# A change to a kernel

A Trainium2 kernel in raw Bass. Each change is traced through the code before it is run; then its result is given, and at the end why.

## The inputs

From the reference program:

~~~python
D_MODEL = 1024
BATCH = 1
SEQ = 256
DEPTH = 1
RET_HEADS = 8
RET_HEAD_DIM = 64
RET_WIDTH = RET_HEADS * RET_HEAD_DIM
RET_CHUNK = 128
MLA_HEADS = 8
MLA_NOPE_DIM = 64
MLA_ROPE_DIM = 32
MLA_V_DIM = 64
MLA_Q_RANK = 256
MLA_KV_RANK = 128
MLA_WIDTH = MLA_HEADS * MLA_V_DIM
MIX_WIDTH = RET_WIDTH + MLA_WIDTH
IN_WIDTH = 4 * RET_WIDTH + MLA_Q_RANK + MLA_KV_RANK + MLA_ROPE_DIM
D_FF = 2816
CONV_WIDTH = 3
Q_BLOCK = 128
ROPE_BASE = 10000.0
EPS = 1e-6
DEPTH_2 = 2
GRID_W = 64
CTX_LEN = 256
LN_EPS = 1e-5
HEAD_DIM = 64
N_HEADS_A = D_MODEL // (2 * HEAD_DIM)
V_DIM = 2 * HEAD_DIM
QK_W = N_HEADS_A * 2 * HEAD_DIM
V_W = N_HEADS_A * V_DIM
ATTN_OUT = V_W
ATTN_SCALE = HEAD_DIM ** -0.5
ROPE_AXIS_PAIRS = HEAD_DIM // 4
CHUNK = 128
SGU_GROUPS = 4
SGU_W = D_MODEL // 2
SGU_GC = SGU_W // SGU_GROUPS
AB_IN = 2 * QK_W + V_W + 2 * SGU_W
AB_OUT = ATTN_OUT + SGU_W
AB_SPLITS = [QK_W, 2 * QK_W, 2 * QK_W + V_W, 2 * QK_W + V_W + SGU_W]
POOL_WINDOWS = (2, 4, 8, 16)
P_HEADS = 8
def setup_inputs(seed=0):
    out = dict(first_inputs(seed))
    for name, value in second_inputs(seed + 1).items():
        if name != "x":
            out[name + "_2"] = value
    return out
def setup_inputs(seed=0):
    import zlib
    import numpy as np
    out = dict(_drawn_inputs(seed))
    spreads = {}
    factors = {'ret_gn_w': 21.324,
     'mla_q_norm_w': 8.0,
     'mla_kv_norm_w': 7.782,
     'ffn_norm_w': 3.328,
     'conv_b': 14.672,
     'ada_b_2': 2.952,
     'diff_lam_2': 5.43,
     'diff_norm_g_2': 21.4,
     'sgu_ln_g_2': 23.136,
     'sgu_ln_b_2': 47.829,
     'sgu_b_2': 7.76,
     'pool_scale_2': 4.804}
    for name, (base, spread) in spreads.items():
        noise = np.random.default_rng([zlib.crc32(name.encode()), seed]).standard_normal(out[name].shape)
        drawn = base * np.exp(spread * noise) if base else spread * noise
        out[name] = __import__('jax').numpy.asarray(drawn.astype(out[name].dtype))
    for name, factor in factors.items():
        out[name] = (out[name] * factor).astype(out[name].dtype)
    return out
~~~

## The kernel

This version passes the check below. Parts that the changes do not touch are left out, as marked.

~~~python
import math
import numpy as np
import concourse.bass as bass
from concourse import mybir
F32 = mybir.dt.float32
F32R = mybir.dt.float32r
F16 = mybir.dt.float16
U32 = mybir.dt.uint32
I32 = mybir.dt.int32
ALU = mybir.AluOpType
ACT = mybir.ActivationFunctionType
AX = mybir.AxisListType.X
SLOTS = 5
ASLOTS = 4
# ... lines 15 to 36 left out
T_IN, T_UQ, T_UKV, T_WO, T_UP, T_DN, T_AB, T_ABO = 0, 8, 10, 23, 31, 75, 97, 129
T_PEER = (141, 431)
T_PIN, T_PG, T_PO, T_END = 413, 421, 423, 703
STAGE = ([(T_IN, "in"), (T_UQ, "lat"), (T_UKV + 1, "in"), (T_WO, "wo"), (T_UP, "up"), (T_DN, "dn"), (T_AB, "ab"), (T_ABO, "abo"),
# ... lines 41 to 45 left out
def in_tile(i, p):
    return T_IN + 4 * i + p + (3 if i >= 2 else 0)
def heads(step, *lags):
    return tuple(step - lag if 0 <= step - lag < 8 else None for lag in lags)
# ... lines 50 to 80 left out
def ada_plan():
# ... lines 82 to 84 left out
    places = [("in", n) for n in (5, 7, 13, 14, 19, 20, 21)] + [("wo", 4)]
    places += [("up", 2 * f) for f in (2, 4, 6, 8, 10, 12, 14, 16, 20, 21)]
    places += [("dn", k) for k in range(20)] + [("dn", 8), ("dn", 16)]
    places.sort(key=lambda s: (("in", "wo", "up", "dn").index(s[0]), s[1]))
    places += [("v", 0, 68 + s + s // 5) for s in range(48)] + [("v", 1, 68 + 2 * s) for s in range(8)]
    for s, slot in enumerate(places):
        if s // 8 == 1:
            put("step0", s, *slot)
            put("step1", s, "up", slot[1] + 2)
        else:
            put("step", s, *slot)
    folds = [("wo_end",), ("up", 37), ("dn", 9), ("dn", 15), ("dn_end",)]
# ... lines 97 to 115 left out
class Plan:
    def __init__(self, nc, A, out):
# ... lines 118 to 123 left out
        self.ring = f("ring", [128, SLOTS, 1024])
# ... lines 125 to 143 left out
        self.aring = a("aring", 2048, [128, ASLOTS, 1024])
# ... lines 145 to 197 left out
        self.S = a("S", 0, [128, 128, 256])
# ... lines 199 to 215 left out
        self.vring = a("vring", 7168, [128, ASLOTS, 1024])
# ... lines 217 to 244 left out
        self.ald = [self.line(f"ada{i}_loaded") for i in range(ASLOTS)]
# ... lines 246 to 338 left out
def pe_fold(q, P, slot):
    for kind, i in ADA_PLAN.get(slot, []):
# ... lines 341 to 344 left out
        q.wait_ge(*P.ada_dve.at(("step", 8 * i + 7)))
# ... lines 346 to 348 left out
        if i == 0:
            q.wait_ge(*P.stage("wo")[2].at(("x1", 0, 1)))
        elif i in (9, 10):
            q.wait_ge(*P.stage("peer0")[2].at(("y", 1, 0)))
        if i in (2, 3):
            q.wait_ge(*P.stage("up")[2].at(("conv", 21)))
# ... lines 355 to 367 left out
    return (P.ada_act if ADA_TASK[i][1] in (2, 5) else P.ada_dve).at(("fold", i))
# ... lines 369 to 371 left out
def pe_in(q, P):
# ... lines 373 to 377 left out
    for i, c in enumerate(IN_CHUNK):
        w = 416 if c == 4 else 512
        for p in range(4):
# ... lines 381 to 400 left out
            elif (i, p) == (1, 3):
                pe_up_latents(q, P)
            elif (i, p) == (2, 2):
                pe_mla_queries(q, P)
            elif (i, p) == (2, 3):
                pe_mla_keys(q, P)
            elif i == 3:
                pe_ret_turn(q, P, p)
            elif (i, p) == (4, 3):
# ... lines 410 to 440 left out
def pe_up_latents(q, P):
# ... lines 442 to 452 left out
    sl = pe_take(q, P, T_UKV)
    for c in range(2):
        for tb in range(2):
# ... lines 456 to 458 left out
            t.then_inc(*pe.mark(("mk", c, tb), *([("used", T_UKV)] if c and tb else [])))
# ... lines 460 to 484 left out
def pe_mla_step(q, P, s):
# ... lines 486 to 497 left out
    if nt is not None:
# ... lines 499 to 502 left out
        elif nt < 6:
# ... lines 504 to 516 left out
def pe_ret_turn(q, P, g):
# ... lines 518 to 521 left out
    elif g == 1:
# ... lines 523 to 558 left out
def pe_mla_out(q, P):
    mdve = P.stage("mla")[2]
    pe = P.stage("wo")[0]
# ... lines 562 to 569 left out
def pe_turns(q, P, pe, banks, src, first, slot=None):
# ... lines 571 to 585 left out
def pe_wo(q, P):
    iact = P.stage("in")[1]
    rdve = P.stage("ret")[2]
    pe, act, dve = P.stage("wo")
    for j, halves in [(j, (0, 1)) for j in range(6)] + [(j, (tb,)) for tb in range(2) for j in (6, 7)]:
        c, p = WO_TILE[j]
        n = T_WO + j
# ... lines 593 to 607 left out
def pe_ret_out(q, P):
    rdve = P.stage("ret")[2]
    pe = P.stage("wo")[0]
# ... lines 611 to 617 left out
def pe_up(q, P):
    wpe, wact, wdve = P.stage("wo")
    pe, act, dve = P.stage("up")
# ... lines 621 to 623 left out
    for f in range(22):
        b = P.ps[f % 4]
        for part in range(2):
            n = T_UP + 2 * f + part
            sl = pe_take(q, P, n)
            if part == 0:
                if f >= 4:
                    q.wait_ge(*dve.at(("conv", f - 4)))
                elif f < 2:
# ... lines 633 to 639 left out
            pe_fold(q, P, ("up", 2 * f + part))
DN_BANK = (4, 5, 6, 0)
def pe_down(q, P):
    udve = P.stage("up")[2]
# ... lines 644 to 687 left out
def ab_bank(P, i, z, tb):
# ... lines 689 to 694 left out
    return fold_out(P, 2) if tb else P.stage("up")[2].at(("conv", 18))
def pe_diff_turn(q, P, name, hf):
# ... lines 697 to 699 left out
    for g in (2 * hf, 2 * hf + 1):
        if name == "QT":
            q.wait_ge(*dve.at(("KTc", g)))
        elif hf == 0:
            q.wait_ge(*bact.at(("turn", 2 * g + (1 if name == "KTc" else 5))))
        elif name == "KTc":
# ... lines 706 to 749 left out
def pe_abo(q, P):
# ... lines 751 to 761 left out
    def tile(c, j, halves=(0, 1)):
        n = T_ABO + 6 * c + j
        sl = pe_take(q, P, n)
        for ks in range(2):
# ... lines 766 to 768 left out
            for tb in halves:
                if k == 0 and tb == 0:
                    q.wait_ge(*dact.at(("x", 15, c)))
                elif k == 0:
# ... lines 773 to 807 left out
def pe_pool(q, P):
# ... lines 809 to 833 left out
    for k in range(8):
# ... lines 835 to 839 left out
        elif k in (4, 6):
# ... lines 841 to 878 left out
def act_hi(q, P, n):
    while P.hi_next <= min(n, T_END - 1):
        m = P.hi_next
        P.hi_next += 1
        w = P.src[m].shape[1]
        if m == 0:
            for z in range(2):
                c = slice(512 * z, 512 * z + 512)
                q.wait_ge(*P.line(f"first{z}_loaded").at("first"))
                q.activation(P.spl[:, 0, c], P.ring[:, 0, c], ACT.Copy).then_inc(
                    *P.hi.mark(("first", z), *([0] if z else [])))
            continue
        q.wait_ge(*P.ld[m % SLOTS].at(m))
        if m >= SLOTS:
            q.wait_ge(*P.used(m - SLOTS))
        q.activation(P.spl[:, m % SLOTS, 0:w], P.ring[:, m % SLOTS, 0:w], ACT.Copy).then_inc(*P.hi.mark(m))
def act_gates(q, P, slot):
    for kind, i in ADA_PLAN.get(slot, []):
        l, qn = ADA_TASK[i if kind == "fold" else 0]
        if kind != "fold" or qn not in (2, 5):
            continue
        j = 2 * l + (qn == 5)
        row = P.ada(i)[3][0:1, :]
        banks = [P.ps[b] for b in FOLD_BANK[i]]
        if j:
            q.wait_ge(*P.line(f"gate{j - 1}_stored").at("row"))
        for n in range(2):
            q.wait_ge(*P.ada_pe.at(("gate", i, n)))
            q.activation(row[:, n * 512:(n + 1) * 512], banks[n][0:1, :], ACT.Copy).then_inc(
                *P.ada_act.mark(("row", i, n), *([("fold", i)] if n else [])))
        q.wait_ge(*P.ada_act.at(("row", i, 1)))
        q.dma_start(P.gsc[j:j + 1, :], row).then_inc(*P.line(f"gate{j}_stored").mark("row", by=16))
def act_row(q, P, name, dst, r, w=1024):
    q.dma_start(dst, P.A["rows"][r:r + 1, 0:w].to_broadcast([128, w])).then_inc(
        *P.line(f"{name}_loaded").mark(name, by=16))
def act_ln_rows(q, P, key, l, j):
    gb, lg, lb, yy = P.ln[key]
    r = 2 * l + j
    q.wait_ge(*P.line(f"gate{r}_stored").at("row"))
    q.dma_start(gb[:, :], P.gsc[r:r + 1, :].to_broadcast([128, 1024])).then_inc(
        *P.line(f"{key}_gb_loaded").mark(f"{key}_gb", by=16))
    act_row(q, P, f"{key}_lg", lg[:, :], 1 + 2 * r)
    act_row(q, P, f"{key}_lb", lb[:, :], 2 + 2 * r)
def act_ready_sqrt(q, P, i):
    q.wait_ge(*P.set_dve.at("eps"))
    q.activation(P.none[:, i:i + 1], P.eps1[:, 0:1], ACT.Sqrt).then_inc(*P.line("none").mark())
def act_in(q, P):
    A = P.A
    pe, act, dve = P.stage("in")
    q.dma_start(P.cols[:, 0:NCOLS], A["cols"]).then_inc(*P.line("cols_loaded").mark("cols", by=16))
    q.dma_start(P.posi[:, :], A["pos"]).then_inc(*P.line("pos_loaded").mark("pos", by=16))
    q.dma_start(P.invf[:, :], A["invf"]).then_inc(*P.line("invf_loaded").mark("invf", by=16))
    q.wait_ge(*P.line("cols_loaded").at("cols"))
    q.activation(P.sc_, P.cols[:, COLS["c"]:COLS["c"] + 16], ACT.Silu).then_inc(*act.mark("silu"))
    for k in range(8):
        if k % 2 == 0:
            q.wait_ge(*P.line(f"xT{k // 2}_loaded").at("xT"))
        q.activation(P.hT[:, 0, k, :], P.xTf[:, k, :], ACT.Copy, scale=P.wcol("attn", k)).then_inc(*act.mark(("hT", k)))
        if k in (1, 3, 7):
            act_hi(q, P, (0, 1, 1, 2)[k // 2])
    q.dma_start(P.xr[:, :, :], A["x"].rearrange("(t p) d -> p t d", p=128)).then_inc(
        *P.line("x_loaded").mark("x", by=16))
    for i in range(5):
        for p in range(4):
            n = in_tile(i, p)
            act_hi(q, P, ahead(n))
            if n == 2:
                act_ready_sqrt(q, P, 7)
                act_hi(q, P, 5)
                act_rows(q, P)
            elif n == 3:
                q.wait_ge(*dve.at("ms1"))
                q.activation(P.ss1, P.ss1, ACT.Sqrt).then_inc(*act.mark("sd1"))
                q.wait_ge(*dve.at("rs1"))
            elif (i, p) == (1, 1):
                act_latents(q, P)
            elif (i, p) == (1, 2):
                q.wait_ge(*dve.at("ang"))
                q.activation(P.cs[:, 1, :, :], P.cs[:, 2, :, :], ACT.Sin).then_inc(*act.mark("sin"))
                q.wait_ge(*dve.at("angabs"))
                kk = P.tmpR[:, 0, 0:64].rearrange("p (t f) -> p t f", t=2)
                q.wait_ge(*P.set_dve.at("eps"))
                q.activation(P.cs[:, 0, :, :], kk, ACT.Sin, scale=-1.0, bias=P.eps1[:, 2:3]).then_inc(*act.mark("cos"))
                q.dma_start(P.amask[:, :], A["amask"]).then_inc(*P.line("amask_loaded").mark("amask", by=16))
            elif (i, p) in ((2, 1), (3, 0)):
                r = i - 2
                q.dma_start(P.rmask[:, 4 * r:4 * r + 4, :], A["rmask"][:, 4 * r:4 * r + 4, :]).then_inc(
                    *P.line(f"rmask{r}_loaded").mark("rmask", by=16))
            elif (i, p) == (2, 3):
                act_mla_turned(q, P, "mqT", P.mqT)
            if i == 3:
                q.wait_ge(*P.stage("ret")[0].at(("qkT", p)))
                q.activation(P.qkT[:, 2 * p:2 * p + 2, :].rearrange("p k t -> p (k t)"), P.ps[1][:, :],
# ... lines 972 to 978 stand in the diff
                act_up_latents(q, P)
            elif (i, p) == (2, 3):
                act_mla_turned(q, P, "mkT", P.mkT)
            for s in MLA_STEPS.get((i, p), ()):
                act_mla_turned_back(q, P, s)
            for s in MLA_STEPS.get((i, p), ()):
                act_mla_exp(q, P, s)
            if (i, p) == (4, 1):
                q.activation(P.none[:, 6:7], P.eps1[:, 0:1], ACT.Silu).then_inc(*P.line("none").mark())
def act_rows(q, P):
    act = P.stage("in")[1]
    q.wait_ge(*P.line("x_loaded").at("x"))
    junk = P.ro[:, :, :].rearrange("p t n -> p (t n)")
    for tb in range(2):
        q.activation(junk, P.xr[:, tb, :], ACT.Square, accum_out=P.ss1[:, tb:tb + 1]).then_inc(*act.mark(("sq1", tb)))
        if tb == 0:
            q.wait_ge(*act.at(("sq1", 0)))
def act_in_out(q, P, i, tb):
    pe, act, dve = P.stage("in")
    c, rs = IN_CHUNK[i], P.rs1[:, tb:tb + 1]
    w = 416 if c == 4 else 512
    b = P.ps[2 * (i % 2) + tb][:, 0:w]
    q.wait_ge(*pe.at(("k", i, 7, tb)))
    if c == 3:
        q.activation(P.mixed[:, tb, 0:512], b, ACT.Silu, scale=rs).then_inc(*act.mark(("ev", i, tb)))
    else:
        q.activation(P.P5[:, tb, c * 512:c * 512 + w], b, ACT.Copy, scale=rs).then_inc(*act.mark(("ev", i, tb)))
def act_latents(q, P):
    iact = P.stage("in")[1]
    pe, act, dve = P.stage("lat")
    junk = P.ro[:, :, :].rearrange("p t n -> p (t n)")
    q.wait_ge(*iact.at(("ev", 0, 1)))
    for ss, a, b, name in ((P.ss2, 2048, 2304, "2"), (P.ss3, 2304, 2432, "3")):
        for tb in range(2):
            if (name, tb) != ("2", 0):
                q.wait_ge(*act.now())
            q.activation(junk[:, 0:b - a], P.P5[:, tb, a:b], ACT.Square, accum_out=ss[:, tb:tb + 1]).then_inc(
                *act.mark(("sq" + name, tb)))
    for k in range(3):
        q.wait_ge(*pe.at(("cT", k // 2)))
        q.activation(P.cT[:, 0, k, :], P.ps[4 + k // 2][:, k % 2 * 256:k % 2 * 256 + 256], ACT.Copy,
                     scale=P.wcol("qn", k) if k < 2 else P.wcol("kvn")).then_inc(*act.mark(("cT", k)))
    for ss, name in ((P.ss2, "2"), (P.ss3, "3")):
        q.wait_ge(*dve.at("ms" + name))
        q.activation(ss, ss, ACT.Sqrt).then_inc(*act.mark("sd" + name))
def act_up_latents(q, P):
    pe, act, dve = P.stage("lat")
    act_hi(q, P, T_UKV + 1)
    q.wait_ge(*dve.at("rs2"))
    for i, (lo, hi) in enumerate(((0, 480), (480, 768))):
        for tb in range(2):
            q.wait_ge(*pe.at(("mq", i, tb)))
            q.activation(P.mq[:, tb, lo // 96:hi // 96, :].rearrange("p h d -> p (h d)"),
                         P.ps[4 + 2 * i + tb][:, 0:hi - lo], ACT.Copy, scale=P.rs2[:, tb:tb + 1]).then_inc(
                *act.mark(("mq", i, tb)))
    act_hi(q, P, T_UKV + 2)
    q.wait_ge(*dve.at("rs3"))
    for c in range(2):
        for tb in range(2):
            q.wait_ge(*pe.at(("mk", c, tb)))
            v = P.ps[4 + 2 * c + tb][:, :].rearrange("p (h d) -> p h d", d=128)
            q.activation(P.mk[:, tb, 4 * c:4 * c + 4, 0:64], v[:, :, 0:64], ACT.Copy,
                         scale=P.rs3[:, tb:tb + 1]).then_inc(*act.mark(("mk", c, tb)))
            q.activation(P.mv[:, tb, c * 256:(c + 1) * 256].rearrange("p (h d) -> p h d", d=64), v[:, :, 64:128],
                         ACT.Copy, scale=P.rs3[:, tb:tb + 1]).then_inc(*act.mark(("mv", c, tb)))
def act_mla_turned(q, P, name, dst):
    pe, act, dve = P.stage("mla")
    for g in range(4):
        q.wait_ge(*pe.at((name, g)))
        q.activation(dst[0:96, 2 * g:2 * g + 2, :].rearrange("p k t -> p (k t)"), P.ps[4 + g][0:96, :],
                     ACT.Copy).then_inc(*act.mark((name, g)))
def act_mla_turned_back(q, P, s):
    pe, act, dve = P.stage("mla")
    nt = heads(s, 2)[0]
    if nt is not None:
        q.wait_ge(*pe.at(("turn", nt)))
        if nt >= 2:
            q.wait_ge(*pe.at(("o", nt - 2)))
        q.activation(P.sT[:, nt % 2, :], P.ps[nt % 2 if nt < 6 else 4 + nt % 2][:, 0:384], ACT.Copy).then_inc(
            *act.mark(("pT", nt)))
def act_mla_exp(q, P, s):
    pe, act, dve = P.stage("mla")
    n = heads(s, 0)[0]
    if n is not None:
# ... lines 1063 to 1066 left out
        for t, (a, b) in enumerate(((0, 128), (128, 384))):
            q.activation(e[:, a:b], e[:, a:b], ACT.Exp, bias=mx[:, n, t:t + 1],
                         accum_out=rsu[:, n, t:t + 1]).then_inc(*act.mark(*([("x", n)] if t else [])))
def act_wo(q, P):
    rdve = P.stage("ret")[2]
    pe, act, dve = P.stage("wo")
# ... lines 1073 to 1093 left out
    act_hi(q, P, T_WO + 3)
# ... lines 1095 to 1097 left out
    act_hi(q, P, T_WO + 4)
    q.wait_ge(*rdve.at(("gnb", 1)))
    q.activation(P.vr, P.vr, ACT.Sqrt).then_inc(*ract.mark("gnsd"))
    act_hi(q, P, T_WO + 6)
    turned(0)
    turned(1)
    act_hi(q, P, T_UP)
    squares(0, 0)
    squares(0, 1)
    for tb in range(2):
# ... lines 1108 to 1110 left out
        q.activation(half(P.hn, tb, 0), half(P.xr, tb, 0), ACT.Copy, scale=P.rs4[:, tb:tb + 1]).then_inc(
            *P.line("up_act").mark(("hn", tb, 0)))
        if tb == 0:
            act_hi(q, P, T_UP + 1)
# ... lines 1115 to 1118 left out
def act_consts_ab(q, P):
    A = P.A
    q.wait_ge(*P.stage("wo")[0].at(("turn", 1)))
# ... lines 1122 to 1129 left out
def act_up(q, P):
    wdve = P.stage("wo")[2]
    pe, act, dve = P.stage("up")
# ... lines 1133 to 1138 left out
    act_hi(q, P, T_UP + 1)
    for n in range(24):
        f = n - 1
        if n < 23:
            act_hi(q, P, T_UP + 2 * n + 2)
# ... lines 1144 to 1146 left out
        if 0 <= f < 22:
            q.wait_ge(*pe.at(("used", T_UP + 2 * f + 1)))
            if f >= 2:
                q.wait_ge(*dve.at(("prod", f - 2)))
            for part in range(2):
                ff = f + 22 * part
                q.activation(P.cv[:, f % 2, part * 256:part * 256 + 256],
                             P.ps[f % 4][:, part * 256:part * 256 + 256], ACT.Identity,
                             scale=P.wcol("cw", 88 + ff), bias=P.wcol("cb", ff)).then_inc(
                    *act.mark(*([("ev", f)] if part else [])))
        if n < 22:
            act_hi(q, P, T_UP + 2 * n + 3)
# ... lines 1159 to 1163 left out
def act_down(q, P):
    pe, act, dve = P.stage("dn")
    for k in range(20):
        act_hi(q, P, T_DN + k + 2 + (k == 19))
        act_gates(q, P, ("dn", k))
        if 4 <= k < 20 and k % 2 == 0:
# ... lines 1170 to 1174 left out
            q.activation(x, x, ACT.Identity, scale=P.adx[:, 1, j:j + 1], bias=P.adx[:, 0, j:j + 1]).then_inc(
# ... lines 1176 to 1179 left out
    for tb in range(2):
# ... lines 1181 to 1186 left out
        q.activation(half(P.xr, tb, 0), half(P.xr, tb, 0), ACT.Copy, scale=P.rs5[:, tb:tb + 1]).then_inc(
            *act.mark(("xn", tb, 0)))
        if tb == 0:
            act_hi(q, P, T_AB + 1)
            q.dma_start(P.lamr[:, 0:256], P.A["lam"].to_broadcast([128, 256])).then_inc(
                *P.line("lam_loaded").mark("lam", by=16))
def act_turned(q, pe, act, ps, tmp, scale, shift):
    for k in range(8):
        if k % 2 == 0:
            q.wait_ge(*pe.at(("turn", k // 2)))
        q.activation(tmp[:, k // 2, k % 2 * 256:k % 2 * 256 + 256], ps[k // 2][:, k % 2 * 256:k % 2 * 256 + 256],
                     ACT.Identity, scale=scale[:, k:k + 1], bias=shift[:, k:k + 1]).then_inc(*act.mark(("turn", k)))
def act_ab(q, P):
# ... lines 1200 to 1203 left out
    act_hi(q, P, T_AB + 1)
    for i, c in enumerate(AB_CHUNK):
        for p in range(4):
            act_hi(q, P, T_AB + 4 * i + p + 2)
# ... lines 1208 to 1219 left out
            elif (i, p) == (6, 1):
                q.wait_ge(*pe.at(("c", 5, 1, 1, 7)))
                act_ln_rows(q, P, "abo", 0, 0)
            elif (i, p) == (7, 1):
# ... lines 1224 to 1227 left out
            if p == 3:
                for tb in range(2):
                    if c < 2:
                        d, f = P.Q[:, tb, c * 512:(c + 1) * 512], ACT.Copy
                    elif c < 4:
                        d, f = P.K[:, tb, (c - 2) * 512:(c - 1) * 512], ACT.Copy
                    elif c < 6:
# ... lines 1235 to 1243 left out
def act_diff_step(q, P, s):
    pe, act, dve = P.stage("da")
    n, nm, nt, nv = ab_step(s)
    if n is not None:
        for m in range(2):
# ... lines 1249 to 1251 left out
            q.activation(P.ex(n, m), P.ps[4 + m][:, :], ACT.Exp, bias=P.nm[:, 2 * n + m:2 * n + m + 1],
# ... lines 1253 to 1269 left out
def act_ln(q, P, key, act, dve, first):
    yy = P.ln[key][3][:, :].rearrange("p (t n) -> p t n", t=2)
    act_ready_sqrt(q, P, ("abo", "peer0", "pool", "peer1").index(key) + 2)
    for tb in range(2):
        v = P.lag[:, 2 * tb + 1:2 * tb + 2]
        q.wait_ge(*dve.at(("var", tb)))
        q.activation(v, v, ACT.Sqrt, bias=P.eps1[:, 1:2]).then_inc(*act.mark(("sd", tb)))
        q.wait_ge(*dve.at(("nb", tb)))
        q.activation(half(P.xr, tb, 1), half(yy, tb, 1), ACT.Identity, scale=v, bias=P.lnb[:, tb:tb + 1]).then_inc(
            *act.mark(("ln", tb, 1)))
        if tb == 0:
            act_hi(q, P, first + 1)
def ln_out(act, dve, tb, c):
    return (act if c else dve).at(("ln", tb, c))
def act_abo(q, P):
    pe, act, dve = P.stage("abo")
    def turned(*groups):
        for g in groups:
# ... lines 1288 to 1291 left out
            elif j == 0:
# ... lines 1293 to 1298 left out
    act_hi(q, P, T_ABO + 2)
# ... lines 1300 to 1303 left out
    act_hi(q, P, T_ABO + 3)
# ... lines 1305 to 1307 left out
    act_hi(q, P, T_ABO + 5)
    turned(2, 3)
    act_hi(q, P, T_ABO + 12)
    act_ln(q, P, "abo", act, dve, T_PEER[0])
def act_peer(q, P, l):
    T = T_PEER[l]
    before = P.stage(("abo", "pool")[l])
# ... lines 1315 to 1319 left out
    act_hi(q, P, T + 2)
# ... lines 1321 to 1325 left out
    for f in range(16):
        act_hi(q, P, T + f + 2)
# ... lines 1328 to 1336 left out
    for p in range(32):
        act_hi(q, P, T + 16 + 2 * p + 2)
        if p:
            act_u2(q, P, l, p - 1)
        act_hi(q, P, T + 16 + 2 * p + 3)
# ... lines 1342 to 1347 left out
    for g in range(32):
        act_hi(q, P, T + 16 + 66 + 2 * g)
# ... lines 1350 to 1355 left out
        if g:
            act_hi(q, P, T + 16 + 67 + 2 * g)
        act_u(q, P, l, 31 + g)
    for j in range(128):
# ... lines 1360 to 1364 left out
        act_hi(q, P, T + 144 + min(j + 2, 128 if l == 0 else 127))
# ... lines 1366 to 1374 left out
    else:
        act_ready_sqrt(q, P, 5)
        for tb in (1, 0):
            v = P.lag[:, 2 * tb + 1:2 * tb + 2]
            q.wait_ge(*dve.at(("var", tb)))
            q.activation(v, v, ACT.Sqrt, bias=P.eps1[:, 1:2]).then_inc(*act.mark(("sd", tb)))
def act_u2(q, P, l, p):
# ... lines 1382 to 1386 left out
    elif p == 32:
# ... lines 1388 to 1401 left out
def act_pool(q, P):
# ... lines 1403 to 1410 left out
    for c in range(2):
        for p in range(4):
            act_hi(q, P, T_PIN + 4 * c + p + 2)
# ... lines 1414 to 1416 left out
    act_hi(q, P, T_PO)
    for g in range(4):
# ... lines 1419 to 1423 left out
        if g % 2:
            act_hi(q, P, T_PG + g // 2 + 2)
    act_hi(q, P, T_PO + 8)
# ... lines 1427 to 1441 left out
def dve_ada(q, P, slot):
    for kind, i in ADA_PLAN.get(slot, []):
        if kind != "fold":
            task, k = i // 8, i % 8
            ring, acc, abr, row = P.ada(task)
            q.wait_ge(*P.ald[i % ASLOTS].at(i))
            if i == 0:
                q.wait_ge(*P.stage("in")[1].at("silu"))
            if k == 0:
                q.wait_ge(*P.abl[task % 2].at(task))
                if task:
                    q.wait_ge(*P.ada_pe.at(("fold", ada_reads(task))))
            for z in {"step0": (0,), "step1": (1,)}.get(kind, (0, 1) if ada_two(task) else (0,)):
                if i:
                    q.wait_ge(*P.ada_dve.at(("acc", z, i - 1)))
                a = acc[:, z if ada_two(task) else ada_half(task), :]
                q.scalar_tensor_tensor(
                    out=a, in0=ring[:, i % ASLOTS, :], scalar=P.sc_[:, 8 * z + k:8 * z + k + 1],
                    in1=abr[:, task % 2, :] if k == 0 else a, op0=ALU.mult, op1=ALU.add).then_inc(
                    *P.ada_dve.mark(("acc", z, i), *([] if kind == "step0" else [("acc", 1, i), ("step", i)])))
    if slot[0] not in ("v", "up", "dn"):
        dve_ada_cols(q, P, slot)
def dve_ada_cols(q, P, slot):
    for kind, i in ADA_PLAN.get(slot, []):
        if kind == "fold" and ADA_TASK[i][1] not in (2, 5):
            l, qn = ADA_TASK[i]
            nz = 2 if ada_two(i) else 1
            for z in range(nz):
                q.wait_ge(*P.ada_pe.at(("cols", i, nz - 1)))
                q.tensor_scalar(P.adx[:, qn, :] if z else P.adc[:, l, {0: 0, 1: 1, 3: 2, 4: 3}[qn], :],
                                P.ps[FOLD_BANK[i][0]][:, FOLD_AT[i] + 8 * z:FOLD_AT[i] + 8 * z + 8], 1.0 if qn in (1, 4) else 0.0,
                                None, ALU.add).then_inc(
                    *P.ada_dve.mark(("cols", i, z), *([("fold", i)] if z == nz - 1 else [])))
def dve_rope(q, L, dst, x, hf, cosA, sinA, scr, event):
    heads = x.shape[1]
    cb = bc(cosA.unsqueeze(1), [128, heads, hf])
    sb = bc(sinA.unsqueeze(1), [128, heads, hf])
    t1, t2, t3, t4 = (s[:, 0:heads * hf].rearrange("p (h f) -> p h f", f=hf) for s in scr)
    x1, x2 = x[:, :, 0:hf], x[:, :, hf:2 * hf]
    q.wait_ge(*L.now())
    q.tensor_tensor(t1, x1, cb, ALU.mult).then_inc(*L.mark())
    q.tensor_tensor(t2, x2, sb, ALU.mult).then_inc(*L.mark())
    q.tensor_tensor(t3, x1, sb, ALU.mult).then_inc(*L.mark())
    q.tensor_tensor(t4, x2, cb, ALU.mult).then_inc(*L.mark())
    q.wait_ge(*L.now())
    q.tensor_tensor(dst[:, :, 0:hf], t1, t2, ALU.subtract).then_inc(*L.mark())
    q.tensor_tensor(dst[:, :, hf:2 * hf], t3, t4, ALU.add).then_inc(*L.mark(event))
def dve_rstd(q, L, act, ss, rs, n, sums, name):
    q.wait_ge(*act.at(sums))
    q.tensor_scalar(ss, ss, 1.0 / n, EPS, ALU.mult, ALU.add).then_inc(*L.mark("ms" + name))
    q.wait_ge(*act.at("sd" + name))
    q.reciprocal(rs, ss).then_inc(*L.mark("rs" + name))
def dve_rstd2(q, L, act, ss, rs, n, tb, name):
    w = rs[:, tb:tb + 1]
    q.wait_ge(*act.at(("sq", 1, tb)))
    q.tensor_tensor(w, ss[:, tb:tb + 1], ss[:, 2 + tb:3 + tb], ALU.add).then_inc(*L.mark())
    q.wait_ge(*L.now())
    q.tensor_scalar(w, w, 1.0 / n, EPS, ALU.mult, ALU.add).then_inc(*L.mark(("ms" + name, tb)))
    q.wait_ge(*act.at(("sd" + name, tb)))
    q.reciprocal(w, w).then_inc(*L.mark(("rs" + name, tb)))
def split_lo(q, L, dst, x, scale, *event):
    if scale is None:
        q.tensor_tensor(dst[1], x, dst[0].bitcast(F32), ALU.subtract).then_inc(*L.mark(*event))
    else:
        q.scalar_tensor_tensor(out=dst[1], in0=x, scalar=scale, in1=dst[0].bitcast(F32), op0=ALU.mult,
                               op1=ALU.subtract).then_inc(*L.mark(*event))
def dve_in(q, P):
    pe, act, dve = P.stage("in")
    for i, v in enumerate((EPS, LN_EPS, math.pi / 2, 0.0)):
        q.memset(P.eps1[:, i:i + 1], v).then_inc(*P.set_dve.mark(*(["eps"] if i == 3 else [])))
    q.wait_ge(*P.set_pool.at("iota"))
    q.tensor_copy(P.iot16[:, :], P.iot[:, :]).then_inc(*P.set_dve.mark("iot16"))
    q.wait_ge(*P.line("cols_loaded").at("cols"))
    for k in range(8):
        q.wait_ge(*act.at(("hT", k)))
        split_lo(q, dve, (P.hT[:, 0, k, :], P.hT[:, 1, k, :]), P.xTf[:, k, :], P.wcol("attn", k), ("hT", k))
        if k in (1, 3):
            dve_lo(q, P, k // 2)
    dve_lo(q, P, 2)
    for i in range(5):
        for p in range(4):
            n = in_tile(i, p)
# ... lines 1524 to 1529 stand in the diff
                dve_mla_max(q, P, s)
            if (i, p) == (4, 2):
                dve_mla_out(q, P)
            dve_ada(q, P, ("in", n))
            for s in RET_STEPS.get((i, p), ()):
                dve_ret_mask(q, P, s)
                if s in (5, 6):
                    dve_mixed_lo(q, P, s - 3)
            if n == 3:
                dve_rstd(q, dve, act, P.ss1, P.rs1, 1024, ("sq1", 1), "1")
            elif (i, p) == (1, 1):
                dve_latents(q, P)
            elif (i, p) == (1, 2):
                q.wait_ge(*act.at("cos"))
# ... lines 1544 to 1552 stand in the diff
                x = P.mq[:, p, :, 64:96]
                dve_rope(q, dve, x, x, 16, P.cs[:, 0, p, 0:32:2], P.cs[:, 1, p, 0:32:2],
                         [P.tmpR[:, 2, j * 128:(j + 1) * 128] for j in range(4)], ("mqr", p))
def dve_angles(q, P):
    dve = P.stage("in")[2]
    ang = P.cs[:, 2, :, :]
    kk = P.tmpR[:, 0, 0:64].rearrange("p (t f) -> p t f", t=2)
    q.wait_ge(*P.line("pos_loaded").at("pos"))
    q.tensor_copy(P.posf, P.posi[:, :]).then_inc(*dve.mark())
    q.wait_ge(*P.line("invf_loaded").at("invf"))
    for tb in range(2):
        q.wait_ge(*dve.now())
        q.tensor_scalar(ang[:, tb, :], P.invf[:, :], P.posf[:, tb:tb + 1], None, ALU.mult).then_inc(*dve.mark())
    q.wait_ge(*dve.now())
    q.tensor_scalar(kk, ang, 1.0 / TWO_PI, MAGIC, ALU.mult, ALU.add).then_inc(*dve.mark())
    q.wait_ge(*dve.now())
    q.tensor_scalar(kk, kk, MAGIC, None, ALU.subtract).then_inc(*dve.mark())
    for v in (C1, C2, C3):
        q.wait_ge(*dve.now())
        q.scalar_tensor_tensor(out=ang, in0=kk, scalar=-v, in1=ang, op0=ALU.mult, op1=ALU.add).then_inc(*dve.mark())
    q.wait_ge(*dve.now())
    q.tensor_scalar(ang, ang, 3.1415925, -3.1415925, ALU.min, ALU.max).then_inc(*dve.mark("ang"))
    q.wait_ge(*dve.now())
    q.scalar_tensor_tensor(out=kk, in0=ang, scalar=-1.0, in1=ang, op0=ALU.mult, op1=ALU.max).then_inc(
        *dve.mark("angabs"))
def dve_ret_rope(q, P, z, tb):
    act, dve = P.stage("in")[1:]
    q.wait_ge(*act.at(("ev", 1 + z, tb)))
    v = P.P5[:, tb, 512 * z:512 * z + 512].rearrange("p (h d) -> p h d", d=64)
    dve_rope(q, dve, v, v, 32, P.cs[:, 0, tb, :], P.cs[:, 1, tb, :], [P.tmpR[:, j, 0:256] for j in range(4)],
             ("rope", z, tb))
def dve_key_rope(q, P, tb):
    dve = P.stage("in")[2]
    kpe = P.tmpR[:, 3, 256:288].rearrange("p (a b) -> p a b", b=32)
    dve_rope(q, dve, kpe, P.P5[:, tb, 2432:2464].rearrange("p (a b) -> p a b", b=32), 16, P.cs[:, 0, tb, 0:32:2],
             P.cs[:, 1, tb, 0:32:2], [P.tmpR[:, 3, j * 16:(j + 1) * 16] for j in range(4)], ("kpe", tb))
    q.wait_ge(*dve.now())
    q.tensor_copy(P.mk[:, tb, :, 64:96], bc(kpe, [128, 8, 32])).then_inc(*dve.mark(("mkr", tb)))
def dve_latents(q, P):
    pe, act, dve = P.stage("lat")
    for ss, n, name in ((P.ss2, 256, "2"), (P.ss3, 128, "3")):
        q.wait_ge(*act.at(("sq" + name, 1)))
        q.tensor_scalar(ss, ss, 1.0 / n, EPS, ALU.mult, ALU.add).then_inc(*dve.mark("ms" + name))
    for k in range(3):
        q.wait_ge(*act.at(("cT", max(k, 1))))
        split_lo(q, dve, (P.cT[:, 0, k, :], P.cT[:, 1, k, :]), P.ps[4 + k // 2][:, k % 2 * 256:k % 2 * 256 + 256],
                 P.wcol("qn", k) if k < 2 else P.wcol("kvn"), ("cT", k))
    for ss, rs, name in ((P.ss2, P.rs2, "2"), (P.ss3, P.rs3, "3")):
        q.wait_ge(*act.at("sd" + name))
        q.reciprocal(rs, ss).then_inc(*dve.mark("rs" + name))
def dve_mla_max(q, P, s):
    n = heads(s, 0)[0]
    if n is None:
        return
    pe, act, dve = P.stage("mla")
    mx = P.mx.rearrange("p (h t) -> p h t", t=2)
    e = P.esb[:, n % 3, :]
    q.wait_ge(*pe.at(("s", n)))
    if n == 0:
        q.wait_ge(*P.line("amask_loaded").at("amask"))
    elif n >= 3:
        q.wait_ge(*pe.at(("turn", n - 3)))
    q.scalar_tensor_tensor(out=e, in0=P.ps[4 + n % 2][:, 0:384], scalar=MSC, in1=P.amask[:, :], op0=ALU.mult,
                           op1=ALU.add).then_inc(*dve.mark(("esb", n)))
    q.wait_ge(*dve.now())
    for t, (a, b) in enumerate(((0, 128), (128, 384))):
        q.tensor_reduce(mx[:, n, t:t + 1], e[:, a:b], AX, ALU.max, negate=True).then_inc(
            *dve.mark(*([("mx", n)] if t else [])))
def dve_mla_out(q, P):
    pe, act, dve = P.stage("mla")
    q.wait_ge(*act.at(("x", 7)))
    q.reciprocal(P.rsu, P.rsu).then_inc(*dve.mark())
    q.wait_ge(*dve.now())
    r3 = P.rsu.rearrange("p (h t) -> p h t", t=2)
    q.wait_ge(*pe.at(("o", 7)))
    for tb in range(2):
        q.tensor_tensor(P.mixed[:, tb, 512:1024].rearrange("p (h d) -> p h d", d=64),
                        P.ps[6 + tb][:, :].rearrange("p (h d) -> p h d", d=64), bc(r3[:, :, tb:tb + 1], [128, 8, 64]),
                        ALU.mult).then_inc(*dve.mark(("mix", tb)))
def dve_ret_mask(q, P, s):
# ... lines 1633 to 1675 left out
def dve_mixed_lo(q, P, g):
    pe, act, dve = P.stage("wo")
# ... lines 1678 to 1684 left out
def dve_wo(q, P):
    pe, act, dve = P.stage("wo")
# ... lines 1687 to 1691 left out
    dve_lo(q, P, T_WO + 3)
# ... lines 1693 to 1695 left out
    dve_lo(q, P, T_WO + 4)
    dve_ret_out(q, P)
    dve_lo(q, P, T_WO + 6)
    dve_mixed_lo(q, P, 0)
    dve_mixed_lo(q, P, 1)
    dve_ada(q, P, ("wo", 4))
    dve_lo(q, P, T_WO + 7)
# ... lines 1703 to 1705 left out
    dve_lo(q, P, T_UP)
# ... lines 1707 to 1712 left out
def dve_up(q, P):
    pe, act, dve = P.stage("up")
    dve_lo(q, P, T_UP + 1)
# ... lines 1716 to 1720 left out
    for n in range(24):
        f = n - 1
        if n < 23:
            dve_lo(q, P, T_UP + 2 * n + 2)
# ... lines 1725 to 1737 left out
        if n < 22:
            dve_lo(q, P, T_UP + 2 * n + 3)
            for part in range(2):
                dve_ada(q, P, ("up", 2 * n + part))
                dve_ada_cols(q, P, ("up", 2 * n + part - 3))
# ... lines 1743 to 1781 left out
def dve_ab(q, P):
# ... lines 1783 to 1809 left out
    for i, c in enumerate(AB_CHUNK):
        for p in range(4):
# ... lines 1812 to 1837 left out
            elif (i, p) == (1, 3):
# ... lines 1839 to 1848 left out
            elif (i, p) == (6, 0):
# ... lines 1850 to 2015 left out
def dve_splits(q, P, tmp, act, dve, n=None):
# ... lines 2017 to 2028 left out
def dve_modulated(q, P, key, pe, act, dve, n=None):
# ... lines 2030 to 2145 left out
def dve_lo(q, P, upto=None):
    while upto is None or P.lo_next <= upto:
        n = P.lo_next
        P.lo_next += 1
        if n == 0:
            for z in range(2):
                c = slice(512 * z, 512 * z + 512)
                q.wait_ge(*P.hi.at(("first", z)))
                q.tensor_tensor(P.low[:, 0, c], P.ring[:, 0, c], P.spl[:, 0, c].bitcast(F32),
                                ALU.subtract).then_inc(*P.lo_dve.mark(("first", z), *([0] if z else [])))
        elif lo_on_dve(n):
            w = P.src[n].shape[1]
            q.wait_ge(*P.hi.at(n))
            q.tensor_tensor(P.low[:, n % SLOTS, 0:w], P.ring[:, n % SLOTS, 0:w],
                            P.spl[:, n % SLOTS, 0:w].bitcast(F32), ALU.subtract).then_inc(*P.lo_dve.mark(n))
            dve_sums(q, P, n)
            if upto is None:
                return
# ... lines 2164 to 2178 left out
    P.sum_next[l] = p + 1
# ... lines 2180 to 2310 left out
def pe_peer(q, P, l):
# ... lines 2312 to 2320 left out
    for f in range(16):
# ... lines 2322 to 2325 left out
        elif f == 2:
            q.wait_ge(*act.at(("turn", 7)))
        elif f % 2 == 0:
# ... lines 2329 to 2366 left out
def pe_u(q, P, l, p):
# ... lines 2368 to 2370 left out
    elif p:
# ... lines 2372 to 2386 left out
    else:
        q.wait_ge(*dve.at(("gm", half_, r - 2) if r >= 2 else ("gm", 0, 30 + r)))
    q.wait_ge(*dve.at(("gab", half_, r)))
    for g in (2 * r, 2 * r + 1):
        for u in range(4):
            o = g % 2 * 256 + u * 64
            for j in range(2):
                t = q.matmul(b[:, o:o + 64], P.Ab[:, r % 2, g % 2 * 4 + u, :], P.Bb[:, r % 2, j, g % 2 * 4 + u, :], start=j == 0, stop=j == 1)
        t.then_inc(*pe.mark(("scat", half_, g)))
def pe_v(q, P, l, j, halves=(0, 1), chunks=(0, 1)):
    pe, act, dve = P.stage(f"peer{l}")
    n = T_PEER[l] + 144 + j
    sl = pe_take(q, P, n)
    q.wait_ge(*dve.at(("ws", j)))
    for tb in halves:
        for c in chunks:
            if j == 0:
                q.wait_ge(*dve.at(("us", 61 + tb)))
            t = mm3(q, P.ps[4 + 2 * tb + c][:, :], cut(both(P.Ws[:, j % 3, :, :]), lambda v: v[:, tb * 128:(tb + 1) * 128]),
                    cut(sl, lambda v: v[:, c * 512:(c + 1) * 512]), j == 0, j == 127)
        if tb and c:
            t.then_inc(*pe.mark(("used", n), ("v", j), *([("y", 1, 1)] if j == 127 else [])))
        elif j == 127:
            t.then_inc(*pe.mark(*[("y", tb, c) for c in chunks]))
def pe_program(q, P):
    pe_in(q, P)
    pe_wo(q, P)
    pe_up(q, P)
    pe_down(q, P)
    pe_ab(q, P)
    pe_abo(q, P)
    pe_peer(q, P, 0)
    pe_pool(q, P)
    pe_peer(q, P, 1)
def pool_program(q, P):
    c = P.set_pool
    q.memset(P.ident[:, :], 0.0).then_inc(*c.mark())
    q.memset(P.ones[:, :], 1.0).then_inc(*c.mark("ones"))
    q.wait_ge(*c.now())
    q.affine_select(out=P.ident[:, :], in_=P.ident[:, :], compare_op=ALU.not_equal, fill=1.0, base=0,
                    pattern=[[-1, 128]], channel_multiplier=1).then_inc(*c.mark("ident"))
    q.iota(P.iot[:, :], pattern=[[1, 128]], base=0, channel_multiplier=0,
           allow_small_or_imprecise_dtypes=True).then_inc(*c.mark("iota"))
    q.memset(P.abr[:, :, :], 0.0).then_inc(*c.mark("abr0"))
    for n in range(T_END):
        for l in range(2):
            if n == T_PEER[l] + 208:
                q.wait_ge(*P.stage(f"peer{l}")[2].at(("ws", 63)))
                q.memset(P.vbr[:, :, :], 0.0).then_inc(*c.mark(("vbr0", l)))
        if lo_on_dve(n):
            continue
        w = P.src[n].shape[1]
        q.wait_ge(*P.hi.at(n))
        q.tensor_tensor(P.low[:, n % SLOTS, 0:w], P.ring[:, n % SLOTS, 0:w],
                        P.spl[:, n % SLOTS, 0:w].bitcast(F32), ALU.subtract).then_inc(*P.lo_pool.mark(n))
def sp_load(q, P, n):
    w = P.src[n].shape[1]
    if n == 0:
        for z in range(2):
            c = slice(512 * z, 512 * z + 512)
            q.dma_start(P.ring[:, 0, c], P.src[0][:, c]).then_inc(*P.line(f"first{z}_loaded").mark("first", by=16))
        return
    if n >= SLOTS:
        q.wait_ge(*P.used(n - SLOTS))
    q.dma_start(P.ring[:, n % SLOTS, 0:w], P.src[n]).then_inc(*P.ld[n % SLOTS].mark(n, by=16))
def sp_ada(q, P, s):
    l, qn = ADA_TASK[s // 8]
    k = s % 8
    if s in (40, 88):
        q.wait_ge(*P.stage(f"peer{(s - 40) // 48}")[2].at(("ws", 63)))
    if s >= ASLOTS:
        q.wait_ge(*P.ada_dve.at(("step", s - ASLOTS)))
    q.dma_start(P.ada(s // 8)[0][:, s % ASLOTS, :],
                P.A["ada_w"][l, k * 128:(k + 1) * 128, qn * 1024:(qn + 1) * 1024]).then_inc(
        *P.ald[s % ASLOTS].mark(s, by=16))
def sp_ada_bias(q, P, i):
    l, qn = ADA_TASK[i]
    if i >= 2:
        q.wait_ge(*P.ada_dve.at(("step", 8 * (i - 2))))
    if i in (0, 5, 11):
# ... lines 2467 to 2476 stand in the diff
    for slot, here in ADA_PLAN.items():
        for kind, s in here:
            if kind in ("step", "step1"):
                n = T_PEER[slot[1]] + 144 + slot[2] + 5 if slot[0] == "v" else ADA_AFTER[slot[0]](slot[1])
                if s + ASLOTS < 96 and (s + ASLOTS < 40 or s >= 40) and (s + ASLOTS < 88 or s >= 88):
                    after.setdefault(n, []).append(("step", s + ASLOTS))
                i = s // 8 + 2
                if s % 8 == 0 and i < 12 and i not in (5, 6, 11):
                    after.setdefault(n, []).append(("bias", i))
    return after
def sp_program(q, P):
    xT = P.A["xT"].rearrange("(k p) t -> p k t", p=128)
    for n in range(4):
        q.dma_start(P.xTf[:, 2 * n:2 * n + 2, :], xT[:, 2 * n:2 * n + 2, :]).then_inc(
            *P.line(f"xT{n}_loaded").mark("xT", by=16))
        sp_load(q, P, n)
    ada = sp_ada_slots()
    for n in range(4, T_END):
        for l in range(2):
            if n == T_PEER[l] + 11:
                for tb in range(2):
                    for c in range(2):
                        q.wait_ge(*P.stage(f"peer{l}")[2].at(("xw", tb, c)))
                q.dma_start(P.xsc[l, :, :], P.xr[:, :, :].rearrange("p t n -> p (t n)")).then_inc(
                    *P.line("x_saved").mark(l, by=16))
            elif n == T_PEER[l] + 244:
                q.wait_ge(*P.stage(f"peer{l}")[2].at(("ws", 63)))
                q.wait_ge(*P.line("x_saved").at(l))
                q.dma_start(P.xr[:, :, :].rearrange("p t n -> p (t n)"), P.xsc[l, :, :]).then_inc(
                    *P.line("x_back").mark(l, by=16))
        sp_load(q, P, n)
        for kind, i in ada.get(n, []):
            (sp_ada if kind == "step" else sp_ada_bias)(q, P, i)
    o = P.out.rearrange("(t p) d -> p t d", p=128)
    for tb in (1, 0):
        for c in range(2):
            w = slice(c * 512, (c + 1) * 512)
            q.wait_ge(*P.line("end_dve").at(("out", tb, c)))
            q.dma_start(o[:, tb, w], P.xr[:, tb, w]).then_inc(*P.stored.mark(("out", tb, c), by=16))
    q.wait_ge(*P.stored.now())
def programs(P, pe, act, dve, pool, sp):
    P.begin()
    pe_program(pe, P)
    act_program(act, P)
    dve_program(dve, P)
    pool_program(pool, P)
    sp_program(sp, P)
def build(nc, A, out):
    P = Plan(nc, A, out)
    t = Tally()
    programs(P, t, t, t, t, t)
    for x in P.lines.values():
        x.strict = True
    programs(P, nc.tensor, nc.scalar, nc.vector, nc.gpsimd, nc.sync)
def _shape_constants():
    f = np.float32
    inv = (np.float32(10000.0) ** (-np.arange(0, 64, 2, dtype=f) / f(64))).astype(f)
    lg = np.log1p(-np.power(2.0, -5.0 - np.arange(8, dtype=np.float64)))
    j = np.arange(128)[:, None]
    i = np.arange(256)[None, :]
    m = np.zeros((128, 8, 384), f)
    for h in range(8):
        for lo, jb, ii in ((0, 0, i), (256, 1, i[:, 128:])):
            d = ii - (j + 128 * jb)
            v = np.where(d >= 0, np.exp(lg[h] * np.maximum(d, 0)), 0.0) * 0.125
            m[:, h, lo:lo + v.shape[1]] = v
    am = np.zeros((128, 384), f)
    q = np.arange(128)[:, None]
    am[:, 0:128] = np.where(np.arange(128)[None, :] <= q, 0.0, NEG)
    am[:, 128:384] = np.where(np.arange(256)[None, :] <= q + 128, 0.0, NEG)
    row = np.repeat(np.arange(4, dtype=f), 64)
    col = np.tile(np.arange(64, dtype=f), 4)
    inv2 = (np.float32(10000.0) ** (-np.arange(16, dtype=f) / f(16))).astype(f)
    ang = np.concatenate([row[:, None] * inv2, col[:, None] * inv2], -1).astype(f)
    c, s = np.cos(ang).astype(f), np.sin(ang).astype(f)
    tab = np.stack([c * f(0.125), s * f(0.125), c, s]).reshape(4, 2, 128, 32).transpose(2, 0, 1, 3)
    pm = np.zeros((4, 256, 256), f)
    for g, w in enumerate((2, 4, 8, 16)):
        for p in range(256):
            lo, hi = max(p - w // 2, 0), min(p + w - w // 2, 256)
# ... lines 2557 to 2581 left out
    I = {k: _np.asarray(v) for k, v in inputs.items()}
# ... lines 2583 to 2634 left out
~~~

## The check

Each version is built for the chip and then run in the instruction-level simulator with its race detector on. The run must end, and the outputs must be finite and agree with the reference within bounds. A version can fail by a data race, a semaphore race, a deadlock, NaN or inf, wrong values, a read of memory that it has not written, or a refusal by the build. The simulator fills memory that was never written with NaN and refuses most reads of bytes that still belong to an earlier tile. The race detector takes semaphore waits and drains, with what follows from them, as order. Queue order serves between TensorE's matmuls and transposes, except in the row-tile case below; on another engine it does not order a compute instruction's write after an earlier compute instruction's read, whatever the distance. It also counts as data races, when nothing orders them, two engines on one PSUM bank and 32-partition quadrant, reads included; two matmuls from different row tiles of one tiling mode into one bank and quadrant; and two Pool instructions in which different Q7 cores both read or both write the same 16 partitions, the cores being counted from each operand's start partition. A wait on an engine's compute instruction covers its earlier compute instructions. Most reads of SBUF or PSUM bytes last written under another tensor's name are refused, padding included.

## Change 1, to the kernel above

~~~diff
--- before.py
+++ after.py
@@ -972,7 +972,7 @@
                              ACT.Copy).then_inc(*act.mark(("qkT", p)))
             if p == 3:
                 if i == 1:
-                    act_hi(q, P, T_UKV)
+                    act_hi(q, P, T_UKV + 1)
                 for tb in range(2):
                     act_in_out(q, P, i, tb)
             if (i, p) == (1, 3):
@@ -1524,6 +1524,8 @@
             dve_lo(q, P, ahead(n))
             if n == 1:
                 dve_angles(q, P)
+            elif n == 7:
+                dve_lo(q, P, T_UKV + 1)
             if i == 3 and p < 2:
                 dve_ret_rope(q, P, 1, p)
             for s in MLA_STEPS.get((i, p), ()):
@@ -1544,9 +1546,9 @@
                 for tb in range(2):
                     dve_key_rope(q, P, tb)
             elif (i, p) == (1, 3):
+                dve_lo(q, P, T_UKV + 2)
                 for tb in range(2):
                     dve_ret_rope(q, P, 0, tb)
-                dve_lo(q, P, T_UKV + 2)
             elif i == 2 and p < 2:
                 if p == 0:
                     q.wait_ge(*P.stage("lat")[1].at(("mq", 1, 1)))
@@ -2467,10 +2469,10 @@
         q.wait_ge(*P.set_pool.at("abr0" if i == 0 else ("vbr0", i // 6)))
     q.dma_start(P.ada(i)[2][0:1, i % 2, :], P.A["ada_b"][l:l + 1, qn * 1024:(qn + 1) * 1024]).then_inc(
         *P.abl[i % 2].mark(i, by=16))
-ADA_AFTER = {"in": lambda n: T_IN + n + 5, "wo": lambda n: T_WO + n + 5, "up": lambda n: T_UP + n + 5,
+ADA_AFTER = {"in": lambda n: T_IN + n + 7, "wo": lambda n: T_WO + n + 5, "up": lambda n: T_UP + n + 5,
              "dn": lambda n: T_DN + n + 5}
 def sp_ada_slots():
-    after = {5: [("bias", 0), ("bias", 1)] + [("step", s) for s in range(ASLOTS)]}
+    after = {6: [("bias", 0), ("bias", 1), ("step", 0)], 8: [("step", 1)], 9: [("step", 2)], 10: [("step", 3)]}
     for l, s0 in enumerate((40, 88)):
         after[T_PEER[l] + 144 + 67] = [("bias", s0 // 8)] + [("bias", 6)] * (l == 0) + [
             ("step", s) for s in range(s0, s0 + ASLOTS)]
~~~

### Trace

1. Hunks in order.
 - ACT, (1,3): `act_hi(q, P, T_UKV)` becomes `T_UKV + 1`, so tile 11 is converted before `act_in_out(1, tb)`. Touches `ring`/`spl` slot 1 and `P.hi`.
 - DVE, n == 7: adds `dve_lo(q, P, T_UKV + 1)`. Touches `low` slots and `lo_dve`.
 - DVE, (1,3): `dve_lo(T_UKV + 2)` moves ahead of the two `dve_ret_rope(0, tb)` calls.
 - `ADA_AFTER["in"]` goes from n+5 to n+7.
 - The `after` seed spreads over 6, 8, 9 and 10. Touches `aring`, `abr`, `ald`, `abl`.

2. Numbers. `in_tile` gives 0–3, 4–7, 11–14, 15–18 and 19–22. T_UQ is 8 and 9, T_UKV is 10. So T_UKV+1 = 11 is in_tile(2,0) and T_UKV+2 = 12. Slots: 11 % 5 = 1 (previous tenant 6), 12 % 5 = 2 (previous tenant 7).

3. Can ACT stall for ever on tile 11? `act_hi` waits `ld[1].at(11)` and `used(6)`; SP's load 11 waits `used(6)` also. PE takes tile 6 at (1,2), before tile 7. ACT's next work is `act_in_out`, waiting `pe.at(("k", 1, 7, tb))`, which is tile 7, so PE frees 6 without needing that eviction. i = 1 accumulates in banks 2 and 3, i = 0 in 0 and 1. The hi of tile 7 comes from the earlier `act_hi(q, P, ahead(n))` at n = 5. The later `act_hi(q, P, T_UKV + 1)` in `act_up_latents` is now empty because `hi_next` is 12; `P.hi` keeps its mark order.

4. Does SP reach load 11? Loads 8, 9 and 10 wait used(3), used(4), used(5). Between them come steps 1–3, which have s < ASLOTS and wait for nothing. Biases 0 and 1 after load 6 wait at most `abr0`, marked by Pool before its tile loop. SP does not block before 11.

5. DVE at n == 7 now waits hi up to 11. What ACT does before that: act_latents at n = 5 needs `ms2`, `ms3` (DVE n = 5), and sin/cos need `ang`, `angabs` (DVE n = 1). PE's tile 6 needs its lo, which DVE's earlier `dve_lo(ahead(n))` or Pool supplies. The remaining PE lines at (1,1) and (1,2) are left out. Nothing printed ties used(6) to DVE work after n = 7 begins, so this wait ends.

6. Overwriting `low` slot 1: is tile 6's PE read finished? DVE waits `P.hi.at(11)`, and ACT issued that conversion only after `q.wait_ge(*P.used(m - SLOTS))`, used(6). Ordered transitively by semaphores. Tile 10 passes likewise through used(5).

7. `dve_lo(12)` before the ropes: hi(12) is in `act_up_latents` after the four mq evictions. Those need `rs2` and the DVE `cT` halves (both n = 5), plus PE's tiles 7, 8 and 9, whose lo is now done by step 5. Load 12 waits used(7). Is any of these behind `("rope", 0, tb)`? The retention turns that consume ropes stand at i == 3 in `pe_in`, after pe_up_latents. ACT's `ev(1, tb)` precedes hi(12) anyway. No cycle appears. The lines 442–452 of pe_up_latents are left out. The rope's scratch safety is its own `q.wait_ge(*L.now())`, on the `in` line, whose mark sequence is not altered since lo uses `lo_dve`.

8. Ada loads, first trips. DVE step 0 at n = 5 needs step 0 and bias 0, after load 6, which waits used(1): satisfiable. Step 1 at n = 7 comes after load 8 (used(3)). Steps 2 and 3 at n = 13 and 14 come after loads 9 and 10.

9. Middle and last trips. s = 0..6 at 5, 7, 13, 14, 19, 20, 21 queue steps 4..10 after 12, 14, 20, 21, 26, 27, 28. Each waits step s, already reached by DVE: step 4 after load 12 waits step 0, and step 5 after load 14 waits step 1, which DVE does in n = 7 before its `dve_lo(12)`. Consumers: step 4 at 19, 5 at 20, 6 at 21 (after load 20, used(15)), 7 at ("wo", 4) (after load 21, used(16)); all earlier than the consumer. Bias 2 lands after 12 and waits step 0. Does the next source overtake? ("wo", 4) gives 23+4+5 = 32 > 28, so steps remain monotonic and each `ald` slot counts in order.

10. `aring` reuse: step s+4 waits `ada_dve.at(("step", s))`, and each slot has its own semaphore with one load in flight. The Trainium skill's DMA page warns that two DMAs in flight sharing a semaphore can meet a wait early; here the previous one was consumed first. Later issue only narrows earlier overlaps in the arena.

11. Weighing: no new operand, shape or name appears. The riskiest new access is DVE's early write of `low` slot 1 for tile 11, closed by used(6) inside `act_hi`. The residual risk is a deadlock through PE lines left out. The forecast is a pass.

Verdict before the run: it passes the check (chance of passing: 88 in 100).

### Result

The version passed the check. It also gave the right result on a Trainium2 chip.

## Why change 1 passed

A near version failed with a data race:

~~~text
RaceCondition: Single-core race (core 0)
WRITE(aring_65) without proper synchronization with prior op WRITE(aring_65) that updates s_ada0_loaded to 32, but this WRITE only waited on s_ada0_loaded >= 16. Both are SDMA packets (numbered per (queue, engine) ring, over the whole run, in the order their producers registered them): prior is packets on HWDGE queue of SP (qSPDynamicHW) engines 0,1,2,3,4,5,6,7,8,9,10,11,12,13,14,15 (#23 on engine 0); current is packets on HWDGE queue of SP (qSPDynamicHW) engines 0,1,2,3,4,5,6,7,8,9,10,11,12,13,14,15 (#25 on engine 0): same ring (engine 0), but no packet from #23 up to (not including) #25 carr [cut]
[cut]
~~~

From that version to this one:

~~~diff
--- before.py
+++ after.py
@@ -2473,6 +2473,5 @@
              "dn": lambda n: T_DN + n + 5}
 def sp_ada_slots():
-    after = {6: [("bias", 0), ("bias", 1), ("step", 0)], 8: [("step", 1)], 9: [("step", 2)], 10: [("step", 3)],
-             11: [("step", 4)]}
+    after = {6: [("bias", 0), ("bias", 1), ("step", 0)], 8: [("step", 1)], 9: [("step", 2)], 10: [("step", 3)]}
     for l, s0 in enumerate((40, 88)):
         after[T_PEER[l] + 144 + 67] = [("bias", s0 // 8)] + [("bias", 6)] * (l == 0) + [
~~~

The place most easily broken is the rebuilt seed of `sp_ada_slots`, because two sources feed its first steps: the literal dictionary and the loop that appends `("step", s + ASLOTS)`. The literal now holds steps 0 to 3 only. The loop supplies step 4 from `s = 0`, whose place is `("in", 5)`, so `T_IN + n + 7` puts it after load 12. Each step is queued once.

In `sp_ada`, slot `s % ASLOTS` is protected by `q.wait_ge(*P.ada_dve.at(("step", s - ASLOTS)))`. That orders a load after the use of the tenant four steps earlier. It cannot order two loads of the same step.

The near version also had `11: [("step", 4)]`, so step 4 was loaded after 11 and again after 12. Both waited for step 0. DVE's step 0 had waited for `ada0_loaded` at 16, and the first load of step 4 raises it to 32. The message says just that: a prior write of `aring_65` takes `s_ada0_loaded` to 32, while the current one waited only for 16. The message prints packet numbers, not steps, but only the two loads of step 4 fit: slot 0's next load, step 8, waits for DVE's step 4, which itself waited for more than 16. Counting SP's DMAs from zero, one packet each, also makes #23 and #25 those two loads, with tile 12's load between them.

The DMA page supplies the rule for these two writes: DMAs through the same engine are not ordered, and a completion wait orders them.

The trace in hindsight. The forecast was right. Steps 8 and 9 decided it: seeds 0 to 3, then "queue steps 4..10 after 12, 14, 20, 21, 26, 27, 28". That list recounts correctly and holds step 4 once, though the trace never asked whether seed and loop could overlap. Step 10 then gave one load in flight per slot.

Step 7 is false where it says "The rope's scratch safety is its own" wait. ACT's cosine reads `tmpR[:, 0, 0:64]`, and DVE's `q.wait_ge(*act.at("cos"))` at (1, 2) covers that read.

Steps 3, 5 and 6 rest on `ahead` and `lo_on_dve`, and steps 5 and 7 on PE lines, all left out. The pass settles their deadlock doubt for this version.

To carry over. When a hand-written load schedule is merged with a generated one, list every load per slot from both sources and check that none appears twice, since a wait for the previous tenant's use does not order two loads of the same tenant.
